# A change to a kernel

A Trainium2 kernel in Tile. Each change is traced through the code before it is run; then its result is given, and at the end why.

## The inputs

From the reference program:

~~~python
D_MODEL = 2048
BATCH = 1
SEQ = 512
DEPTH = 1
DEC_BATCH = 8
DEC_SEQ = 1
PAST_LEN = 4096
PAGE_SIZE = 128
MIX_WIDTH = D_MODEL
DN_WIDTH = MIX_WIDTH // 2
DN_HEADS = 8
DN_HEAD_DIM = DN_WIDTH // DN_HEADS
CONV_W = 4
CHUNK = 64
POOL_WIDTH = MIX_WIDTH - DN_WIDTH
POOL_WINDOWS = (2, 4, 8, 16)
N_POOL_GROUPS = len(POOL_WINDOWS)
POOL_GROUP = POOL_WIDTH // N_POOL_GROUPS
POOL_BUF = max(POOL_WINDOWS) - 1
D_FF = -(-8 * D_MODEL // (3 * 256)) * 256
IN_COLS = 4 * DN_WIDTH + 2 * DN_HEADS + POOL_WIDTH
EPS = 1e-6
kernel_name = "hymba_gdn_pool_decoder_step"
_drawn_inputs = setup_inputs
def setup_inputs(seed: int = 0) -> dict:
    key = jax.random.key(seed)
    ks = jax.random.split(key, 20)
    f32 = jnp.float32
    def nrm(k, shape, scale):
        return jax.random.normal(k, shape, f32) * scale
    x_prompt = nrm(ks[0], (BATCH, SEQ, D_MODEL), 1.0)
    x_sample = nrm(ks[1], (DEC_BATCH, DEC_SEQ, D_MODEL), 1.0)
    state_delta = nrm(ks[2], (DEPTH, DEC_BATCH, DN_HEADS, DN_HEAD_DIM, DN_HEAD_DIM), DN_HEAD_DIM ** -0.5)
    state_conv = nrm(ks[3], (DEPTH, DEC_BATCH, CONV_W - 1, 3 * DN_WIDTH), 1.0)
    state_pool = nrm(ks[4], (DEPTH, DEC_BATCH, POOL_BUF, POOL_WIDTH), 1.0)
    norm_mix = 1.0 + nrm(ks[5], (DEPTH, D_MODEL), 0.02)
    w_in = nrm(ks[6], (DEPTH, D_MODEL, IN_COLS), D_MODEL ** -0.5)
    conv_w = nrm(ks[7], (DEPTH, CONV_W, 3 * DN_WIDTH), CONV_W ** -0.5)
    a_log = jnp.log(jax.random.uniform(ks[8], (DEPTH, DN_HEADS), f32, 1.0, 16.0))
    dt = jnp.exp(jax.random.uniform(ks[9], (DEPTH, DN_HEADS), f32, math.log(1e-3), math.log(1e-1)))
    dt_bias = dt + jnp.log(-jnp.expm1(-dt))
    dn_norm = 1.0 + nrm(ks[10], (DEPTH, DN_HEAD_DIM), 0.02)
    w_pool = nrm(ks[11], (DEPTH, N_POOL_GROUPS, POOL_GROUP, POOL_GROUP), POOL_GROUP ** -0.5)
    pool_scale = 1.0 + nrm(ks[12], (DEPTH, POOL_WIDTH), 0.1)
    w_out = nrm(ks[13], (DEPTH, MIX_WIDTH, D_MODEL), (2 * DEPTH * MIX_WIDTH) ** -0.5)
    norm_ffn = 1.0 + nrm(ks[14], (DEPTH, D_MODEL), 0.02)
    w_gate_up = nrm(ks[15], (DEPTH, D_MODEL, 2 * D_FF), D_MODEL ** -0.5)
    w_down = nrm(ks[16], (DEPTH, D_FF, D_MODEL), (2 * DEPTH * D_FF) ** -0.5)
    norm_final = 1.0 + nrm(ks[17], (D_MODEL,), 0.02)
    return {"x_prompt": x_prompt, "x_sample": x_sample,
            "state_delta": state_delta, "state_conv": state_conv, "state_pool": state_pool,
            "norm_mix": norm_mix, "w_in": w_in, "conv_w": conv_w, "a_log": a_log,
            "dt_bias": dt_bias, "dn_norm": dn_norm, "w_pool": w_pool, "pool_scale": pool_scale,
            "w_out": w_out, "norm_ffn": norm_ffn, "w_gate_up": w_gate_up, "w_down": w_down,
            "norm_final": norm_final}
def setup_inputs(seed=0):
    import zlib
    import numpy as np
    out = dict(_drawn_inputs(seed))
    spreads = {}
    factors = {'dn_norm': 8.0, 'norm_ffn': 5.457, 'norm_final': 2.816}
    for name, (base, spread) in spreads.items():
        noise = np.random.default_rng([zlib.crc32(name.encode()), seed]).standard_normal(out[name].shape)
        drawn = base * np.exp(spread * noise) if base else spread * noise
        out[name] = __import__('jax').numpy.asarray(drawn.astype(out[name].dtype))
    for name, factor in factors.items():
        out[name] = (out[name] * factor).astype(out[name].dtype)
    return out
~~~

## The kernel

This version passes the check below. Parts that the changes do not touch are left out, as marked.

~~~python
from contextlib import ExitStack
import concourse.bass as bass
import concourse.tile as tile
from concourse import mybir
from concourse._compat import with_exitstack
from concourse.masks import make_identity
F32 = mybir.dt.float32
F32R = mybir.dt.float32r
I32 = mybir.dt.int32
AF = mybir.ActivationFunctionType
ALU = mybir.AluOpType
AX = mybir.AxisListType
PSUM = bass.MemoryType.PSUM
DRAM = bass.MemoryType.DRAM
P = 128
D = 2048
KT = D // P
NB = 8
SEQ = 512
NTOK = NB + SEQ
# ... lines 21 to 24 left out
EPS = 1e-6
POOLBUF = 15
CHUNKS = ((0, 264), (264, 520))
HALF = NTOK // 2
FP = FT // 2
SIZES = (7, 7, 8)
HG = 8
BUFS = {
    "ext": 2, "y": 1, "ys": 2, "g3": 3, "junk": 1, "ss": 2, "rr": 2, "nb": 1, "u": 1, "tm": 2, "xt_": 1, "uu": 2,
    "qts": 1, "fq": 2, "aq": 1, "vs": 1, "R": 2, "W": 2, "S": 2, "so": 2, "ro": 2, "s0": 2, "s2": 1, "kd": 4, "st": 2,
}
SKEW = 3
AHEAD = 2000
# ... lines 38 to 40 left out
    def add(self, task, track=0, delay=0):
# ... lines 42 to 56 left out
def decoder_kernel(ctx, tc, x_prompt, x_sample, state_delta, state_conv, state_pool, norm_mix, w_in,
# ... lines 58 to 61 left out
    te, act, dve, pool, sp = nc.tensor, nc.scalar, nc.vector, nc.gpsimd, nc.sync
    const = ctx.enter_context(tc.tile_pool(name="const", bufs=1))
    dram = ctx.enter_context(tc.tile_pool(name="dram", bufs=1, space=DRAM))
    ps_mm = ctx.enter_context(tc.tile_pool(name="ps_mm", bufs=3, space=PSUM))
    ps_dn = ctx.enter_context(tc.tile_pool(name="ps_dn", bufs=5, space=PSUM))
    wpl = ctx.enter_context(tc.tile_pool(name="wpl", bufs=3))
    xs_ = ExitStack()
    xpl = xs_.enter_context(tc.tile_pool(name="xpl", bufs=1))
    mpl = ctx.enter_context(tc.tile_pool(name="mpl", bufs=1, side="right"))
    c1s = ExitStack()
    c1 = c1s.enter_context(tc.tile_pool(name="c1", bufs=1, side="right"))
    def pst():
        return ps_dn.tile([P, 512], F32, tag="dn", name="dn")
    ident = const.tile([P, P], F32, name="ident")
    make_identity(nc, ident)
    ones = const.tile([P, P], F32, name="ones")
    pool.memset(ones, 1.0)
    triu = c1.tile([P, P], F32, name="triu")
    pool.affine_select(out=triu, in_=ones, compare_op=ALU.is_ge, fill=0.0, base=0,
                       pattern=[[1, P]], channel_multiplier=-1)
    stril = c1.tile([P, P], F32, name="stril")
    pool.affine_select(out=stril, in_=ones, compare_op=ALU.is_gt, fill=0.0, base=0,
                       pattern=[[-1, P]], channel_multiplier=1)
    mneg = c1.tile([P, P], F32, name="mneg")
# ... lines 86 to 88 left out
    striu = c1.tile([P, P], F32, name="striu")
    pool.affine_select(out=striu, in_=ones, compare_op=ALU.is_gt, fill=0.0, base=0,
                       pattern=[[1, P]], channel_multiplier=-1)
    i32 = c1.tile([P, 32], F32, name="i32")
    s32 = c1.tile([P, 32], F32, name="s32")
    for q in range(4):
        r = slice(32 * q, 32 * q + 32)
        pool.tensor_copy(i32[r, :], ident[r, r])
# ... lines 97 to 100 left out
    pool.memset(epst, EPS)
    xh = xpl.tile([P, KT, NTOK], F32R, name="xh")
    xl = xpl.tile([P, KT, NTOK], F32R, name="xl")
    mixa = mpl.tile([P, 8, NTOK], F32, name="mixa")
    mixb = mpl.tile([P, 8, NTOK], F32, name="mixb")
    mix = [mixa[:, k, :] for k in range(8)] + [mixb[:, k, :] for k in range(8)]
    xhk = [xh[:, k, :] for k in range(KT)]
    xlk = [xl[:, k, :] for k in range(KT)]
    xs_d = dram.tile([KT, P, NTOK], F32, name="xs_d")
    h_d = dram.tile([KT, P, NTOK], F32, name="h_d")
    a_d = dram.tile([FP, P, 8, HALF], F32, name="a_d")
    weave = Weave()
    def granule(view, k0, n, mcols, parts=None):
        raw = wpl.tile([P, HG * P], F32, tag="raw", name="raw")
        hi = wpl.tile([P, HG * P], F32R, tag="hi", name="hi")
        lo = wpl.tile([P, HG * P], F32R, tag="lo", name="lo")
        f = n * mcols
        def load():
            sp.dma_start(raw[:, :f].rearrange("p (k c) -> p k c", k=n), view[:, k0:k0 + n, :])
        def cut(eng):
            if eng is act:
                act.copy(hi[:, :f], raw[:, :f])
            else:
                dve.tensor_tensor(lo[:, :f], raw[:, :f], hi[:, :f].bitcast(F32), op=ALU.subtract)
        if parts is None:
            with tc.high_priority(offset=AHEAD):
# ... lines 127 to 129 left out
        else:
            parts.append((load, cut))
        return (hi[:, :f].rearrange("p (k c) -> p k c", k=n),
                lo[:, :f].rearrange("p (k c) -> p k c", k=n))
    def weights(view, K, parts=None):
# ... lines 135 to 138 left out
        for n in sizes:
            hi, lo = granule(view, k0, n, P, parts)
# ... lines 141 to 144 left out
    def accumulators():
        return [ps_mm.tile([P, c1 - c0], F32, tag="mm", name="mm") for c0, c1 in CHUNKS]
    def step(acc, w, hi, lo, ci, k):
        c0, c1 = CHUNKS[ci]
        wh, wl = w[k]
        te.matmul(acc[ci], wh, hi[k][:, c0:c1], start=(k == 0), stop=False)
        te.matmul(acc[ci], wh, lo[k][:, c0:c1], start=False, stop=False)
        te.matmul(acc[ci], wl, hi[k][:, c0:c1], start=False, stop=(k == len(w) - 1))
    def product(w, hi, lo, evict, acc=None, done=0, skew=SKEW):
        K = len(w)
        acc = acc or accumulators()
        def finish(ci):
            with tc.high_priority(offset=AHEAD):
                evict(ci, *CHUNKS[ci], acc[ci])
        for i in range(K + skew):
            if i < K:
                if i >= done:
                    step(acc, w, hi, lo, 0, i)
                if i == K - 1:
                    finish(0)
            if i >= skew:
                step(acc, w, hi, lo, 1, i - skew)
# ... lines 167 to 170 left out
    def split(hi, lo, src):
        act.copy(hi, src)
        dve.tensor_tensor(lo, src, hi.bitcast(F32), op=ALU.subtract)
    def part(hk, half, k0=0, k1=8):
        return (mixa, mixb)[hk][:, k0:k1, HALF * half:HALF * half + HALF]
    def subtract(dst, a, b, eng=dve):
        n = dst.shape[1]
        for r in (slice(0, n // 2), slice(n // 2, n)):
            eng.tensor_tensor(dst[:, r, :], a[:, r, :], b[:, r, :], op=ALU.subtract)
    def mixed(k0, k1):
        b11, t1, b21, b22 = (part(hk, half, k0, k1) for hk in range(2) for half in range(2))
        subtract(b22, b22, t1)
        subtract(b21, b21, b22)
        subtract(t1, b22, b11, pool)
    def pow_mhalf(out, src):
        n = src.shape[0]
        pool.tensor_tensor(out, src, mhalf[:n, :src.shape[1]], op=ALU.pow)
    def rsqrt_wide(r, v, t):
        act.activation(t, v, AF.Sqrt)
        dve.reciprocal(r, t)
        dve.tensor_tensor(t, v, r, op=ALU.mult)
        dve.tensor_tensor(t, t, r, op=ALU.mult)
        dve.tensor_scalar(t, t, -0.5, 1.5, op0=ALU.mult, op1=ALU.add)
        dve.tensor_tensor(r, r, t, op=ALU.mult)
    def win_view(c0):
# ... lines 196 to 202 stand in the diff
    def nmix(k):
        return prm[:, 96 + k:97 + k]
    def nffn(k):
        return prm[:, 112 + k:113 + k]
    def nfin(k):
        return prm[:, 128 + k:129 + k]
    def pscale(k):
        return prm[:, 144 + k:145 + k]
    dnw = prm[:, 152:153]
    with tc.tile_pool(name="ph0", bufs=2) as ph0, tc.high_priority(offset=10 * AHEAD), tc.manual_schedule():
        pr1 = ph0.tile([P, P], F32, name="pr1", bufs=1)
# ... lines 214 to 220 stand in the diff
            return slice(NB + P * (ti - 1), NB + P * ti) if ti else slice(0, NB)
        def square_sums(ti, eng, cols=slice(0, D), j=0):
            src, out = xts[ti][:, cols], ss0[:, 2 * ti + j:2 * ti + j + 1]
            sq = ph0.tile([P, D], mybir.dt.bfloat16, name=f"sq{j}", bufs=1)[:, :src.shape[1]]
            if eng is act:
                act.activation(sq, src, AF.Square, accum_out=out)
            else:
                dve.scalar_tensor_tensor(sq, src, 1.0, src, op0=ALU.mult, op1=ALU.mult, accum_out=out)
        def roots(ti, parts=1):
            s, r = ss0[:, 2 * ti:2 * ti + 1], rs0[:, ti:ti + 1]
            if parts == 2:
                dve.tensor_tensor(s, s, ss0[:, 2 * ti + 1:2 * ti + 2], op=ALU.add)
            dve.tensor_scalar(s, s, 1.0 / D, EPS, op0=ALU.mult, op1=ALU.add)
            pow_mhalf(r, s)
        def spread(ti):
            dg = ph0.tile([P, P], F32, name="dg")
            dve.tensor_scalar(dg, ident, rs0[:, ti:ti + 1], None, op0=ALU.mult)
            pb = pst()
            te.matmul(pb[:, :P], ones, dg, start=True, stop=True)
            return pb
        def rows(ti, pb):
            dve.tensor_copy(rb[:, span(ti)], pb[:, :P])
        class Block:
            def __init__(self, ti, kg):
                self.ti, self.kg = ti, kg
                self.half = (mixa, mixb)[kg // 2]
                self.raw = self.half[:, 4 * (kg % 2):4 * (kg % 2) + 4, span(ti)]
                self.hi = xh[:, 4 * kg:4 * kg + 4, span(ti)]
                self.lo = xl[:, 4 * kg:4 * kg + 4, span(ti)]
            def turn(self):
                self.pt = pt = pst()
                for kk in range(4):
                    k = 4 * self.kg + kk
                    te.transpose(pt[:, kk * P:(kk + 1) * P], xts[self.ti][:, k * P:(k + 1) * P], ident)
            def fetch(self):
# ... lines 256 to 264 stand in the diff
                eng.tensor_tensor(self.lo, self.xm, self.hi.bitcast(F32), op=ALU.subtract)
        def load_x(ti):
            sp.dma_start(xts[ti], x_prompt[0][P * (ti - 1):P * ti, :])
        load_x(1)
        sp.dma_start(pr1[96:112, :], norm_mix[0].rearrange("(t p) -> t p", p=P))
        sp.dma_start(pr1[112:128, :], norm_ffn[0].rearrange("(t p) -> t p", p=P))
        sp.dma_start(pr1[0:96, :], conv_w[0].rearrange("i (t p) -> (i t) p", p=P))
        load_x(2)
        sp.dma_start(xts[0], x_sample.rearrange("b s (k p) -> (b s k) p", p=P))
        parts = []
# ... lines 275 to 284 stand in the diff
        sp.dma_start(pr2[24:25, :], dn_norm[0:1, :])
        sp.dma_start(adt[:, 0:H], a_log[0:1, :].broadcast_to([P, H]))
        sp.dma_start(adt[:, H:2 * H], dt_bias[0:1, :].broadcast_to([P, H]))
        pool.affine_select(out=sel, in_=ones[:, 0:NB], compare_op=ALU.is_ge, fill=0.0, base=0,
                           pattern=[[-KT, NB]], channel_multiplier=1)
        pool.affine_select(out=sel, in_=sel, compare_op=ALU.is_ge, fill=0.0, base=KT - 1,
                           pattern=[[KT, NB]], channel_multiplier=-1)
        ptp = pst()
        te.transpose(ptp[:, 0:128], pr1, ident)
        dve.tensor_copy(prm[:, 0:128], ptp[:, 0:128])
        acc_first, acc_second = accumulators(), accumulators()
        B = [Block(ti, kg) for ti in (1, 2) for kg in range(4)]
        B += [Block(ti, kg) for ti, kg in ((3, 0), (3, 1), (4, 0), (4, 1), (3, 2), (4, 2), (3, 3), (4, 3))]
        def first(ci, k0, k1):
            for k in range(k0, k1):
                step(acc_first, w_first, xhk, xlk, ci, k)
        def second(ci, k0, k1):
            for k in range(k0, k1):
                step(acc_second, w_second, xhk, xlk, ci, k)
# ... lines 304 to 436 stand in the diff
    HB = H * NB
    u_d = dram.tile([HB, P], F32, name="u_d")
    kns = const.tile([P, H, NB], F32, name="kns")
    sgb = const.tile([P, 2, H, NB], F32, name="sgb")
    with ExitStack() as p1:
        p1.enter_context(tc.manual_schedule(engines={mybir.EngineType.PE}))
        gt = p1.enter_context(tc.tile_pool(name="gt", bufs=1))
        d1 = p1.enter_context(tc.tile_pool(name="d1", bufs=1))
        def d1tile(tag, shape, name, dtype=F32):
            return d1.tile(shape, dtype, tag=tag, name=name, bufs=BUFS[tag])
# ... lines 447 to 452 left out
                        x[1] += n
                        return x[0][:, x[1] - n:x[1]]
                raise ValueError(n)
            return take
        gcs = gt.tile([P, NCH, H], F32, name="gcs")
        negc = gt.tile([P, NCH, H], F32, name="negc")
        edec = gt.tile([P, NCH, H], F32, name="edec")
        egl = gt.tile([P, NCH, H], F32, name="egl")
# ... lines 461 to 466 stand in the diff
                pa = pst()[:32, :c1 - c0]
                for k in range(KT):
                    te.matmul(pa, wba[:, k, :], xh[:, k, c0:c1], start=(k == 0), stop=False)
# ... lines 470 to 476 stand in the diff
                te.transpose(pt[:, 32 * c:32 * c + 32], bas[:, NB + P * c:NB + P * (c + 1)], ident[:32, :32])
            pt2 = pst()
            te.transpose(pt2[:NB, 0:32], bas[:, 0:NB], ident[:32, :32])
            bt2 = take(160).rearrange("p (c j) -> p c j", c=5)
            dve.memset(bt2[:, 4, :], 0.0)
            dve.tensor_copy(bt2[:, 0:4, :], pt[:, 0:128].rearrange("p (c j) -> p c j", c=4))
            dve.tensor_copy(bt2[:NB, 4, :], pt2[:NB, 0:32])
            bt = take(80).rearrange("p (c j) -> p c j", c=5)
# ... lines 485 to 497 left out
            dve.tensor_tensor(ax, bt[:, :, 8:16], db.rearrange("p (o h) -> p o h", o=1).broadcast_to([P, 5, H]),
# ... lines 499 to 512 left out
            dve.scalar_tensor_tensor(gtok, ax, -1.0, al.rearrange("p (o h) -> p o h", o=1).broadcast_to([P, 5, H]),
# ... lines 514 to 519 left out
            te.matmul(pg[:, 64:96], ones, g4, start=True, stop=True)
# ... lines 521 to 536 left out
            dve.tensor_tensor(ds_, es.rearrange("p a (h o) -> p (a h) o", o=1).broadcast_to([NB, 2 * H, NB]),
                              ident[:NB, :NB].rearrange("p (o b) -> p o b", o=1).broadcast_to([NB, 2 * H, NB]),
# ... lines 539 to 541 left out
            te.matmul(pe_[:, 0:128], ones[:NB, :], ds_.rearrange("p a b -> p (a b)"), start=True, stop=True)
# ... lines 543 to 545 left out
        ccs = gt.tile([P, NB, 24], F32, name="ccs")
        ccp = gt.tile([P, 3, 24], F32, name="ccp")
        pcs = gt.tile([P, NB, 8], F32, name="pcs")
# ... lines 549 to 552 left out
        def load_rows(rows, tags):
            out = []
            r0 = 0
            for tag in tags:
                n = min(rows.shape[0] - r0, SEQ)
                if n < P:
                    nt = d1tile(tag, [P, P], "nt")
                    sp.dma_start(nt[:n, :], rows[r0:r0 + n, :])
                    out.append((r0, [nt[:n, :]]))
                else:
                    n = n // P * P
                    nt = d1tile(tag, [P, NCH, P], "nt")
                    sp.dma_start(nt[:, :n // P, :], rows[r0:r0 + n, :].rearrange("(j p) c -> p j c", p=P))
# ... lines 566 to 568 left out
        def turned(dst, pieces):
            for r0, tiles in pieces:
                pt = pst()
                n = 0
                for t in tiles:
                    m = t.shape[0]
                    te.transpose(pt[:, n:n + m], t, ident[:m, :m])
                    n += m
                dve.tensor_copy(dst[:, r0:r0 + n], pt[:, :n])
                yield 1
        def states():
            take = scratch("u", "nb")
            sct = take(576).rearrange("p (b i t) -> p b i t", b=NB, i=3)
            conv_rows = load_rows(state_conv[0].rearrange("b i (t p) -> (b i t) p", p=P), ("uu", "R"))
            pool_rows = load_rows(state_pool[0].rearrange("b j (t p) -> (b j t) p", p=P), ("uu", "xt_", "R"))
# ... lines 584 to 586 left out
            for i in range(3):
                wv = prm[:, i * 24:(i + 1) * 24].rearrange("p (t o) -> p t o", o=1).broadcast_to([P, 24, NB])
# ... lines 589 to 621 left out
            return a.rearrange("p (c j) -> p c j", c=NCH)
        def bc3(a):
            return a.rearrange("p (c o) -> p c o", o=1).broadcast_to([P, NCH, P])
        def ck(c):
            return slice(P * c, P * (c + 1))
        def qkv_tile(sec, h, out, w=None, acc=None, done=0):
            t = sec * 8 + h
            ext = d1tile("ext", [P, 3 + SEQ], "ext")
# ... lines 630 to 639 stand in the diff
                for ci, (c0, c1) in enumerate(CHUNKS):
                    evict(ci, c0, c1, acc[ci])
            y = d1tile("y", [P, SEQ], "y")
            dve.tensor_scalar(y, ext[:, 0:SEQ], cw(0, t), None, op0=ALU.mult)
            for i in range(1, 4):
                dve.scalar_tensor_tensor(y, ext[:, i:i + SEQ], cw(i, t), y, op0=ALU.mult, op1=ALU.add)
            act.activation(out, y, AF.Silu)
            pool.tensor_copy(ccp[:, :, t], ext[:, SEQ:SEQ + 3])
        def decay(h):
            gcb = d1tile("g3", [P, SEQ], "gcb")
            sp.dma_start(gcb, gcr_d[h:h + 1, :].broadcast_to([P, SEQ]))
            dm = d1tile("g3", [P, SEQ], "dm")
            for c in range(NCH):
                dve.scalar_tensor_tensor(dm[:, ck(c)], gcb[:, ck(c)], gcs[:, c, h:h + 1], mneg,
                                         op0=ALU.subtract, op1=ALU.min)
# ... lines 655 to 660 left out
        def keys(h):
            kT, nn = mixb[:, h % 4, 0:SEQ], mixb[:, 4 + h % 4, 0:SEQ]
# ... lines 663 to 668 left out
            for c in range(NCH):
                te.transpose(ktp[:, ck(c)], kT[:, ck(c)], ident)
            ss = d1tile("ss", [P, NCH], "ss")
            squares(ktp, ss)
            dve.tensor_scalar(ss, ss, EPS, None, op0=ALU.add)
            rr = d1tile("rr", [P, NCH], "rr")
            pow_mhalf(rr, ss)
# ... lines 676 to 686 left out
            for q in range(4):
                r = slice(32 * q, 32 * q + 32)
                sp.dma_start(nd_d[h, q].rearrange("c s j -> s c j"), nn3[r, :, r])
            for q in range(4):
                r = slice(32 * q, 32 * q + 32)
                pool.memset(nn3[r, :, r], 0.0)
        def eliminate(b):
            hs = slice(4 * b, 4 * b + 4)
# ... lines 695 to 700 left out
            for t in range(31, 0, -1):
# ... lines 702 to 704 left out
                dve.tensor_tensor(tv, nb[:, 0:t, t:t + 1].broadcast_to([64, t, w]),
                                  u[:, t:t + 1, t:32].broadcast_to([64, t, w]), op=ALU.mult)
                dve.tensor_tensor(u[:, 0:t, t:32], u[:, 0:t, t:32], tv, op=ALU.subtract)
# ... lines 708 to 712 left out
        def delta(h, qT, vT):
            kT, nn, kd = mixb[:, h % 4, 0:SEQ], mixb[:, 4 + h % 4, 0:SEQ], kds[h]
# ... lines 715 to 719 left out
            qts = d1tile("qts", [P, SEQ], "qts")
            dve.tensor_tensor(qts, qT, gcb, op=ALU.mult)
# ... lines 722 to 725 left out
            act.copy(xt_, xp)
            qtp = pst()
            for c in range(NCH):
                te.transpose(qtp[:, ck(c)], qT[:, ck(c)], ident)
            ss = d1tile("ss", [P, NCH], "ss")
            squares(qtp, ss)
            dve.tensor_scalar(ss, ss, EPS, None, op0=ALU.add)
            fq = d1tile("fq", [P, NCH], "fq")
            pow_mhalf(fq, ss)
# ... lines 735 to 738 left out
            for it in range(3):
# ... lines 740 to 742 left out
                nxt = d1tile("uu", [P, SEQ], "uu")
# ... lines 744 to 753 left out
                if it == 1:
                    vtp = pst()
                    for c in range(NCH):
                        te.transpose(vtp[:, ck(c)], vT[:, ck(c)], ident)
# ... lines 758 to 762 left out
            for c in range(NCH):
# ... lines 764 to 776 left out
                act.copy(W, wp[:, 0:P])
# ... lines 778 to 783 left out
                else:
                    dve.scalar_tensor_tensor(S2, S, egl[:, c, h:h + 1], dp[:, 0:P], op0=ALU.mult, op1=ALU.add)
                    te.matmul(op_[:, ck(c)], qts[:, ck(c)], S, start=True, stop=False)
# ... lines 787 to 795 left out
            dve.tensor_scalar(so, so, 1.0 / P, EPS, op0=ALU.mult, op1=ALU.add)
            pow_mhalf(ro, so)
# ... lines 798 to 801 left out
        def gate(h, on):
            otp = pst()
            for c in range(NCH):
                te.transpose(otp[:, ck(c)], on[:, ck(c)], ident)
            yield 1
            dve.scalar_tensor_tensor(mix[h][:, NB:NTOK], otp, dnw, mix[h][:, NB:NTOK], op0=ALU.mult, op1=ALU.mult)
        smp = {}
        def sample_norms():
# ... lines 810 to 812 left out
            dve.tensor_tensor(ys, ccs.rearrange("p b t -> p t b"),
                              prm[:, 72:96].rearrange("p (t o) -> p t o", o=1).broadcast_to([P, 24, NB]), op=ALU.mult)
            dve.tensor_tensor(ys, ys, scv, op=ALU.add)
            act.activation(kqs[:, :, :, 1], ys[:, 0:8, :], AF.Silu)
            act.activation(kqs[:, :, :, 0], ys[:, 8:16, :], AF.Silu)
            act.activation(vsm, ys[:, 16:24, :], AF.Silu)
            kk, qq = kqs[:, :, :, 0], kqs[:, :, :, 1]
            sq = take(192).rearrange("p (a h b) -> p a h b", a=3, h=H)
            pool.tensor_tensor(sq[:, 0], kk, kk, op=ALU.mult)
            pool.tensor_tensor(sq[:, 1], qq, qq, op=ALU.mult)
            pool.tensor_tensor(sq[:, 2], kk, qq, op=ALU.mult)
            yield 8
            pn = pst()
            te.matmul(pn[:, 0:192], ones, sq.rearrange("p a h b -> p (a h b)"), start=True, stop=True)
            nv = take(128)
            dve.tensor_scalar(nv, pn[:, 0:128], EPS, None, op0=ALU.add)
# ... lines 829 to 833 left out
            dve.tensor_tensor(kns, kk, rn[:, 0:64].rearrange("p (h b) -> p h b", h=H), op=ALU.mult)
            smp["kq"] = take(2 * HB)
        def sample_product(h):
            pk = pst()
            for hf in range(2):
                s0 = d1tile("uu", [P, 4, P], "s0")
# ... lines 840 to 845 left out
        def sample_out():
# ... lines 847 to 856 left out
            dve.tensor_tensor(us, vv, ks, op=ALU.subtract)
# ... lines 858 to 865 left out
            te.matmul(po[:, 0:HB], ones, t1, start=True, stop=True)
            ov, ro = take(HB), take(HB)
            dve.tensor_scalar(ov, po[:, 0:HB], 1.0 / P, EPS, op0=ALU.mult, op1=ALU.add)
            rsqrt_wide(ro, ov, take(HB))
            dve.tensor_tensor(ro, ro, qs, op=ALU.mult)
            dve.scalar_tensor_tensor(mixa[:, :, 0:NB], ro.rearrange("p (h b) -> p h b", h=H), dnw, mixa[:, :, 0:NB],
                                     op0=ALU.mult, op1=ALU.mult)
            pu = pst()
            te.transpose(pu[:HB, 0:P], us, ident)
# ... lines 875 to 878 left out
        def conv_out():
            for half in range(2):
                pt = pst()
                te.transpose(pt[:96, 0:P], ccs[:, 4 * half:4 * half + 4, :].rearrange("p b t -> p (b t)"), ident)
                st = d1tile("st", [P, P], "st")
                dve.tensor_copy(st[:96, :], pt[:96, 0:P])
                for b in range(4):
                    act.dma_start(nc_sample[0, 4 * half + b, 2, :].rearrange("(t p) -> t p", p=P),
                                 st[24 * b:24 * b + 24, :])
                yield 1
            pt = pst()
            te.transpose(pt[:72, 0:P], ccp.rearrange("p j t -> p (j t)"), ident)
            st = d1tile("st", [P, P], "st")
            dve.tensor_copy(st[:72, :], pt[:72, 0:P])
            sp.dma_start(nc_prompt[0, 0].rearrange("j (t p) -> (j t) p", p=P), st[:72, :])
# ... lines 894 to 900 stand in the diff
            gi = t // 2
            win = 2 << gi
            w = weights(win_view(4112 + t * P), KT)
            pe0 = d1tile("s0", [P, 528], "pe0")
# ... lines 905 to 914 stand in the diff
            d = 1
            while d < win:
                lo = 15 - (win - 2 * d)
                nxt = d1tile("g3", [P, 528], "pes")
                dve.tensor_tensor(nxt[:, lo:527], cur[:, lo:527], cur[:, lo - d:527 - d], op=ALU.add)
                cur = nxt
                d *= 2
            dve.tensor_tensor(cur[:, 15:15 + win - 1], cur[:, 15:15 + win - 1], rcnt[:, gi, 0:win - 1], op=ALU.mult)
            pw = d1tile("s2", [P, NTOK], "pw")
            dve.scalar_tensor_tensor(pw[:, NB:NTOK], cur[:, 15:527], 1.0 / win, pe0[:, 15:527],
                                     op0=ALU.mult, op1=ALU.subtract)
            dve.tensor_tensor(pw[:, 0:NB], spv[:, :, t], pcs[:, :, t], op=ALU.add)
            dve.scalar_tensor_tensor(pw[:, 0:NB], pw[:, 0:NB], 1.0 / win, pcs[:, :, t],
                                     op0=ALU.mult, op1=ALU.subtract)
            hi, lo = operands(t)
            split(hi, lo, pw)
        def pool_mix(gi, dh, dl):
            hi, lo = granule(wpv[:, gi], 0, 2, 256)
            yield 1
            for mo in range(2):
                w = [(hi[:, k, mo * P:(mo + 1) * P], lo[:, k, mo * P:(mo + 1) * P]) for k in range(2)]
                m = 8 + 2 * gi + mo
                for ci, (c0, c1) in enumerate(CHUNKS):
                    acc = {ci: pst()[:, :c1 - c0]}
                    for k in range(2):
                        step(acc, w, dh, dl, ci, k)
                    with tc.high_priority(offset=AHEAD):
                        act.activation(mix[m][:, c0:c1], acc[ci], AF.Copy, scale=pscale(m - 8))
                    yield 1
        def pool_out():
            pt = pst()
            te.transpose(pt[:64, 0:P], pcs.rearrange("p b t -> p (b t)"), ident)
            st = d1tile("st", [P, P], "st")
            dve.tensor_copy(st[:64, :], pt[:64, 0:P])
# ... lines 949 to 951 left out
            pt = pst()
            te.transpose(pt[:120, 0:P], pcp.rearrange("p j t -> p (j t)"), ident)
            st = d1tile("st", [P, P], "st")
            dve.tensor_copy(st[:120, :], pt[:120, 0:P])
            sp.dma_start(np_prompt[0, 0].rearrange("j (t p) -> (j t) p", p=P), st[:120, :])
        def qv_tiles(h):
            utf = utfs[h % 2].rearrange("p a c j -> p (a c) j")
            for q in range(4):
                r = slice(32 * q, 32 * q + 32)
# ... lines 961 to 967 left out
        for b in range(2):
            for h in range(4 * b, 4 * b + 4):
                qkv_tile(1, h, mixb[:, h % 4, 0:SEQ],
                         *{0: (w_first, acc_first, KT), 1: (w_second, acc_second, 8)}.get(h, ()))
# ... lines 972 to 986 left out
        def operands(t):
            gi = t // 2
            if gi not in splits:
                tags = ("ext", "ext") if gi == 3 else (("aq", "vs"), ("qts", "xt_"))[gi % 2]
                dh = [d1tile(x, [P, NTOK], "dh", F32R) for x in tags]
                dl = [d1tile("kd", [P, NTOK], "dl", F32R) for _ in range(2)]
# ... lines 993 to 1000 left out
        subtract(part(0, 1), part(0, 1), part(0, 0))
        for k in order[:14]:
            split(xhk[k], xlk[k], mix[k])
        w = weights(w_out[0].rearrange("(k p) c -> p k c", p=P)[:, :, 8 * P:9 * P], KT)
        acc_out = [ps_mm.tile([P, HALF], F32, tag="mm", name="mm") for _ in range(3)]
        def step_out(i, half):
            k = order[i]
            (wh, wl), c = w[k], slice(HALF * half, HALF * half + HALF)
            acc = acc_out[2 if half else k // 8]
            start, stop = i == 0 or not half and i == 8, i == KT - 1 or not half and i == 7
            te.matmul(acc, wh, xhk[k][:, c], start=start, stop=False)
            te.matmul(acc, wh, xlk[k][:, c], start=False, stop=False)
            te.matmul(acc, wl, xhk[k][:, c], start=False, stop=stop)
        for i in range(KT + SKEW):
            if i == 14:
                weave.finish(1)
                for k in order[14:]:
                    split(xhk[k], xlk[k], mix[k])
            if i < KT:
# ... lines 1020 to 1026 left out
    def stacked(name, bufs=1, side="left"):
        stack = ExitStack()
        return stack, stack.enter_context(tc.tile_pool(name=name, bufs=bufs, side=side, reuse_waits="tile"))
# ... lines 1030 to 1034 left out
    sqa = p2a.tile([P, NTOK], F32, name="sqa")
    rb2 = p2a.tile([P, NTOK], F32, name="rb2")
# ... lines 1037 to 1041 left out
    forms = {"B11": (xh[:, 0:8, 0:HALF], xl[:, 0:8, 0:HALF]), "B21": (xh[:, 8:16, 0:HALF], xl[:, 8:16, 0:HALF]),
             "B22": (xh[:, 8:16, HALF:], xl[:, 8:16, HALF:]), "T1": (xh[:, 0:8, HALF:], xl[:, 0:8, HALF:]),
# ... lines 1044 to 1049 left out
    fb = mixb.rearrange("p k c -> p (k c)")
    quarters = mixa[:, 0:4, :].rearrange("p k c -> p (k c)").rearrange("p (q c) -> p q c", q=8)
    rows = [mix[m] for m in (4, 5, 10, 11, 12, 13, 14, 15)]
    def load_raw(src, t=None):
        if t is None:
            t = wpl.tile([P, HG * P], F32, tag="raw", name="raw")
# ... lines 1056 to 1058 left out
    def cut_raw(raw, pool_=wpl):
        n = raw.shape[1]
        hi = pool_.tile([P, HG * P], F32R, tag="hi", name="hi")[:, :n]
        lo = pool_.tile([P, HG * P], F32R, tag="lo", name="lo")[:, :n]
        act.copy(hi, raw)
        dve.tensor_tensor(lo, raw, hi.bitcast(F32), op=ALU.subtract)
        return [x.rearrange("p (k c) -> p k c", c=P) for x in (hi, lo)]
    def passes(acc, w, form, start=True, stop=True, ks=None):
        (wh, wl), (xf, xg) = w, forms[form]
        for k in ks or range(wh.shape[1]):
            te.matmul(acc, wh[:, k, :], xf[:, k, :], start=start and k == 0, stop=False)
            te.matmul(acc, wh[:, k, :], xg[:, k, :], start=False, stop=False)
            te.matmul(acc, wl[:, k, :], xf[:, k, :], start=False, stop=stop and k == wh.shape[1] - 1)
    class Pair:
        def __init__(self, view, out):
            self.view, self.out, self.raw, self.w, self.bank, self.between = view, out, {}, {}, {}, {}
        def load(self, name, t=None):
            self.raw[name] = load_raw(self.view(int(name[1]) - 1, int(name[2]) - 1), t)
        def cut(self, name, pool_=wpl):
            self.w[name] = cut_raw(self.raw[name], pool_)
        def add(self, name):
            r = self.raw
            a, b, dst, op = {"S3": ("A11", "A21", "A21", ALU.subtract), "S2": ("A22", "S3", "A22", ALU.subtract),
                             "S1": ("S2", "A11", "A11", ALU.add), "S4": ("A12", "S2", "A12", ALU.subtract)}[name]
# ... lines 1083 to 1093 left out
        def combine(self, n):
            m1, u2, u3 = (cm[:, q, :] for q in range(3))
            b = self.bank
            if n == "M1":
                act.copy(m1, b[n])
# ... lines 1099 to 1109 left out
        def plain(self, hook):
# ... lines 1111 to 1115 left out
            for i in range(2):
                act.copy(cm[:, i, :], a[i])
# ... lines 1118 to 1157 left out
    def gate_out(i, half, a, b):
        c = slice(HALF * half, HALF * half + HALF)
        dve.tensor_tensor(sg[:, i, c], a, b, op=ALU.add)
        act.activation(sg[:, i, c], sg[:, i, c], AF.Silu)
# ... lines 1162 to 1170 left out
    def to_dram(fp):
        q = quarters
        pool.tensor_tensor(q[:, 4:8:2, :], q[:, 1:4:2, :], q[:, 0:2, :], op=ALU.subtract)
        pool.tensor_tensor(q[:, 5, :], q[:, 3, :], q[:, 4, :], op=ALU.subtract)
# ... lines 1175 to 1194 left out
    def roots(half):
        pn = pst()
        for j, t0 in enumerate((0, P, HALF - P)):
            te.matmul(pn[:, 2 * j:2 * j + 2], sqa[:, HALF * half + t0:HALF * half + t0 + P], ones[:, 0:2],
                      start=True, stop=True)
        sv = p2a.tile([P, 3], F32, tag="sv", name="sv")
        rv = p2a.tile([P, 3], F32, tag="rv", name="rv")
        dve.tensor_scalar(sv, pn[:, 0:6].rearrange("p (j o) -> p j o", o=2)[:, :, 0], 1.0 / D, EPS,
                          op0=ALU.mult, op1=ALU.add)
        pow_mhalf(rv, sv)
        return rv
# ... lines 1206 to 1210 left out
    def spread(half, dg):
        pb = pst()[:, :HALF]
        te.matmul(pb, ones, dg, start=True, stop=True)
        act.copy(rb2[:, HALF * half:HALF * half + HALF], pb)
# ... lines 1215 to 1218 left out
    def normed(hk, half, k0, k1, eng=dve):
        x, rb = part(hk, half, k0, k1), rb2[:, HALF * half:HALF * half + HALF]
# ... lines 1221 to 1225 left out
        hi, lo = forms[name]
# ... lines 1227 to 1282 left out
    for half, c in enumerate(halves):
# ... lines 1284 to 1325 left out
        dve.tensor_tensor(x, x, acc, op=ALU.add)
# ... lines 1327 to 1333 left out
    for half in range(2):
# ... lines 1335 to 1421 left out
    def second(step):
        if step == 0:
            gu[2].load("A22")
            cut_form("T4", part(1, 0))
            gu[2].load("A21", fb[:, 0:1024])
        elif step == 1:
            gu[2].load("A12")
        elif step == 2:
            gu[2].cut("A11")
            gu[2].add("S3")
        elif step == 3:
            gu[2].cut("A22")
        else:
            gu[2].cut("S3")
            gu[2].add("S2")
# ... lines 1437 to 1440 left out
    def fetch(name, part_):
        n = SIZES[part_]
        staged[name] = []
        for r in range(0, n, 2):
            k = min(2, n - r)
            if part_ == 0:
                st = rows[len(spare) % len(rows)]
                spare.append(name)
            else:
                st = stage[-1][1].tile([P, NTOK], F32, tag="st", name="st", bufs=7)
            st = st.rearrange("p (k c) -> p k c", k=2)[:, 0:k, :]
            fp = sum(SIZES[:part_]) + r
            pool.dma_start(st, a_d[fp:fp + k, :, QUARTER.index(name), :].rearrange("k p c -> p k c"))
            staged[name].append((r, st))
# ... lines 1455 to 1457 left out
        hi, lo = forms[name]
# ... lines 1459 to 1463 left out
    def squares(now=False):
        if ready and (now or ready[0][3] < clock[0]):
            m, c0, c1, _ = ready.pop(0)
            x = mix[m][:, c0:c1]
            first = m == 2 * ORDER[0]
# ... lines 1469 to 1477 left out
    def down_pair(part_, mp):
        q0, q1 = sum(SIZES[:part_]), sum(SIZES[:part_ + 1])
        def out(i, half, a, b):
            m, c0 = 2 * mp + i, HALF * half
# ... lines 1482 to 1490 left out
    ORDER = (3, 2, 5, 6, 7, 4, 0, 1)
# ... lines 1492 to 1496 left out
    def turn(events, p, r21, part_=0):
        for x in events:
            if x[0] == "+":
                p.load(x[1:], r21 if x == "+A21" else None)
            elif x[0] in "A-":
                p.cut(x.strip("-"))
            elif x[0] == "S":
                p.add(x)
            elif x[0] == "<":
                fetch(x[1:], part_)
            else:
                fill(x, part_)
# ... lines 1509 to 1548 left out
    def tokens(t, r, kgs=range(4)):
# ... lines 1550 to 1552 left out
        for kg in kgs:
            pt = pst()[:NT]
# ... lines 1555 to 1637 left out
~~~

## The check

Each version is built for the chip and then run in the instruction-level simulator with its race detector on. The run must end, and the outputs must be finite and agree with the reference within bounds. A version can fail by a data race, a semaphore race, a deadlock, NaN or inf, wrong values, a read of memory that it has not written, or a refusal by the build. The simulator fills memory that was never written with NaN and refuses most reads of bytes that still belong to an earlier tile. Tile gives a tile its slot at its first write; tiles of one tag take their slots in the order in which the code first writes them, while other ready work may be reordered; a deadlock over slots is found when the kernel is built.

## Change 1, to the kernel above

~~~diff
--- before.py
+++ after.py
@@ -196,7 +196,7 @@
         return w_in[0].rearrange("(k p) c -> p k c", p=P)[:, :, c0:c0 + P]
     prm = const.tile([P, 160], F32, name="prm")
     wba_raw = c1.tile([P, KT, 16], F32, name="wba_raw")
-    wba = c1.tile([P, KT, 32], F32R, name="wba")
+    rb = c1.tile([P, NTOK], F32, name="rb")
     adt = c1.tile([P, 2 * H], F32, name="adt")
     def cw(i, t):
         return prm[:, i * 24 + t:i * 24 + t + 1]
@@ -214,7 +214,6 @@
         pr2 = ph0.tile([32, P], F32, name="pr2", bufs=1)
         ss0 = ph0.tile([P, 10], F32, name="ss0", bufs=1)
         rs0 = ph0.tile([P, 8], F32, name="rs0", bufs=1)
-        rb = ph0.tile([P, NTOK], F32, name="rb", bufs=1)
         sel = ph0.tile([P, NB], F32, name="sel", bufs=1)
         xts = [ph0.tile([P, D if ti else P], F32, name=f"xt{ti}", bufs=1) for ti in range(5)]
         def span(ti):
@@ -256,9 +255,9 @@
                 act.copy(self.raw, self.pt.rearrange("p (k c) -> p k c", k=4))
             def norm(self):
                 self.xm = ph0.tile([P, 4, P], F32, name="xm", bufs=4)
-                for kk in range(4):
-                    dve.scalar_tensor_tensor(self.xm[:, kk, :], self.raw[:, kk, :], nmix(4 * self.kg + kk),
-                                             rb[:, span(self.ti)], op0=ALU.mult, op1=ALU.mult)
+                w = prm[:, 96 + 4 * self.kg:100 + 4 * self.kg].rearrange("p (k o) -> p k o", o=1)
+                dve.tensor_tensor(self.xm, self.pt.rearrange("p (k c) -> p k c", k=4), w.broadcast_to([P, 4, P]),
+                                  op=ALU.mult)
             def high(self):
                 act.copy(self.hi, self.xm)
             def low(self, eng):
@@ -275,10 +274,10 @@
         w_first = weights(win_view(1024), KT, parts)
         w_second = weights(win_view(1024 + P), KT, parts)
         parts[0][0]()
+        parts[1][0]()
         load_x(3)
-        parts[1][0]()
+        parts[2][0]()
         load_x(4)
-        parts[2][0]()
         sp.dma_start(wba_raw, w_in[0].rearrange("(k p) c -> p k c", p=P)[:, :, 4096:4112])
         sp.dma_start(pr2[0:16, :], norm_final.rearrange("(t p) -> t p", p=P))
         sp.dma_start(pr2[16:24, :], pool_scale[0].rearrange("(t p) -> t p", p=P))
@@ -304,133 +303,96 @@
         def spill(kg):
             half, r = (mixa, mixb)[kg // 2], slice(4 * (kg % 2), 4 * (kg % 2) + 4)
             sp.dma_start(xs_d[4 * kg:4 * kg + 4].rearrange("k p c -> p k c"), half[:, r, :])
-        square_sums(1, act, slice(0, D // 2), 0)
-        square_sums(1, dve, slice(D // 2, D), 1)
-        B[0].turn()
-        B[1].turn()
-        B[0].fetch()
-        roots(1, 2)
-        B[1].fetch()
-        square_sums(0, act, slice(0, P))
-        square_sums(2, act)
-        B[2].turn()
-        pb = spread(1)
-        rows(1, pb)
-        B[3].turn()
-        B[2].fetch()
-        sb = ph0.tile([P, P], F32, name="sb", bufs=1)
-        dve.tensor_scalar(sb, ones, ss0[:, 0:1], None, op0=ALU.mult)
-        B[0].norm()
-        roots(2)
-        pb = pst()
-        te.matmul(pb[:, :NB], sb, sel, start=True, stop=True)
-        dve.tensor_scalar(rb[:, 0:NB], pb[:, :NB], 1.0 / D, EPS, op0=ALU.mult, op1=ALU.add)
-        pow_mhalf(rb[:, 0:NB], rb[:, 0:NB])
-        B[3].fetch()
-        pt0 = pst()
-        te.transpose(pt0[:, 0:P], xts[0], ident)
+        def cut_weights(i):
+            parts[i][1](act)
+            parts[i][1](dve)
+        def samples():
+            pt0 = pst()
+            te.transpose(pt0[:, 0:P], xts[0], ident)
+            v = pt0[:, 0:P].rearrange("p (b k) -> p k b", k=KT)
+            xms = ph0.tile([P, KT, NB], F32, name="xms", bufs=1)
+            dve.tensor_tensor(xms, v, prm[:, 96:112].rearrange("p (k o) -> p k o", o=1).broadcast_to([P, KT, NB]),
+                              op=ALU.mult)
+            act.copy(xh[:, :, 0:NB], xms)
+            for half in range(2):
+                act.copy((mixa, mixb)[half][:, :, 0:NB], v[:, 8 * half:8 * half + 8, :])
+            dve.tensor_tensor(xl[:, :, 0:NB], xms, xh[:, :, 0:NB].bitcast(F32), op=ALU.subtract)
+        def sample_roots():
+            square_sums(0, act, slice(0, P))
+            sb = ph0.tile([P, P], F32, name="sb", bufs=1)
+            dve.tensor_scalar(sb, ones, ss0[:, 0:1], None, op0=ALU.mult)
+            pb = pst()
+            te.matmul(pb[:, :NB], sb, sel, start=True, stop=True)
+            dve.tensor_scalar(rb[:, 0:NB], pb[:, :NB], 1.0 / D, EPS, op0=ALU.mult, op1=ALU.add)
+            pow_mhalf(rb[:, 0:NB], rb[:, 0:NB])
+        for i in range(4):
+            B[i].turn()
+        LOW = (dve, pool, pool, dve, dve, pool, dve, pool)
+        for i in range(4):
+            B[i].norm()
+            B[i].fetch()
+            B[i].high()
+            if i:
+                B[i - 1].low(LOW[i - 1])
         B[4].turn()
-        B[1].norm()
-        B[0].high()
-        for half in range(2):
-            act.copy((mixa, mixb)[half][:, :, 0:NB],
-                     pt0[:, 0:P].rearrange("p (b k) -> p k b", k=KT)[:, 8 * half:8 * half + 8, :])
+        samples()
+        B[4].norm()
+        B[4].high()
+        B[3].low(LOW[3])
+        B[4].low(LOW[4])
         B[5].turn()
-        pb = spread(2)
+        cut_weights(0)
         B[4].fetch()
-        B[2].norm()
-        B[1].high()
-        B[0].low(pool)
-        B[5].fetch()
-        B[6].turn()
-        B[3].norm()
-        B[1].low(pool)
-        B[2].high()
-        rows(2, pb)
-        B[6].fetch()
-        B[7].turn()
-        B[3].high()
-        B[7].fetch()
-        B[4].norm()
-        B[3].low(pool)
-        B[2].low(dve)
-        parts[0][1](act)
-        B[5].norm()
-        B[4].high()
-        B[4].low(pool)
-        B[5].high()
-        xms = ph0.tile([P, KT, NB], F32, name="xms", bufs=1)
-        for half in range(2):
-            r = slice(8 * half, 8 * half + 8)
-            dve.tensor_tensor(xms[:, r, :], (mixa, mixb)[half][:, :, 0:NB],
-                              prm[:, 96 + 8 * half:104 + 8 * half].rearrange("p (k o) -> p k o", o=1)
-                              .broadcast_to([P, 8, NB]), op=ALU.mult)
-        dve.tensor_tensor(xms, xms, rb[:, 0:NB].rearrange("p (o b) -> p o b", o=1).broadcast_to([P, KT, NB]),
-                          op=ALU.mult)
-        act.copy(xh[:, :, 0:NB], xms)
-        parts[0][1](dve)
-        B[6].norm()
-        B[6].high()
-        B[5].low(pool)
-        dve.tensor_tensor(xl[:, :, 0:NB], xms, xh[:, :, 0:NB].bitcast(F32), op=ALU.subtract)
-        first(0, 0, 4)
-        square_sums(3, act)
-        roots(3)
-        for i in range(8, 12):
-            B[i].turn()
-        pb3 = spread(3)
-        B[7].norm()
-        parts[1][1](act)
-        B[7].high()
-        B[6].low(pool)
-        parts[1][1](dve)
-        B[7].low(dve)
-        rows(3, pb3)
-        B[8].fetch()
-        B[9].fetch()
+        for i in (5, 6, 7):
+            if i < 7:
+                B[i + 1].turn()
+            B[i].norm()
+            B[i].high()
+            B[i].low(LOW[i])
+            B[i].fetch()
+            if i == 5:
+                first(0, 0, 4)
+        first(0, 4, 8)
+        cut_weights(1)
+        B[8].turn()
+        first(0, 8, 12)
+        B[9].turn()
+        first(0, 12, 16)
+        sample_roots()
+        square_sums(1, act)
+        roots(1)
+        cut_weights(2)
+        for i in range(8, 16):
+            B[i].norm()
+            B[i].high()
+            B[i].fetch()
+            if i + 2 < 16:
+                B[i + 2].turn()
+            B[i].low((dve, pool)[i % 2])
+            if i == 8:
+                second(0, 0, 8)
+                parts[3][0]()
+            if i == 10:
+                first(1, 0, 4)
+                square_sums(2, act)
+                roots(2)
+                cut_weights(3)
+            if i == 12:
+                first(1, 4, 8)
+                second(0, 8, 12)
+            if i == 13:
+                square_sums(3, act)
+                roots(3)
+                second(0, 12, 16)
         square_sums(4, act)
-        B[10].fetch()
-        B[8].norm()
-        B[8].high()
-        B[9].norm()
         roots(4)
-        B[12].turn()
-        first(0, 4, 8)
-        parts[2][1](act)
-        B[11].fetch()
-        B[9].high()
-        pb4 = spread(4)
-        B[13].turn()
-        B[8].low(pool)
-        parts[2][1](dve)
-        rows(4, pb4)
-        B[9].low(pool)
-        first(0, 8, 12)
-        B[12].fetch()
-        B[13].fetch()
-        first(0, 12, 16)
-        for i in range(10, 19):
-            if i < 16:
-                B[i].norm()
-            if i + 4 < 16:
-                B[i + 4].turn()
-                B[i + 4].fetch()
-            if i == 11:
-                second(0, 0, 4)
-            if i == 13:
-                second(0, 4, 8)
-            if 11 <= i < 17:
-                B[i - 1].high()
-            if 12 <= i < 18:
-                B[i - 2].low((dve, pool, pool)[i % 3])
-            if i in (14, 16, 17, 18):
-                first(1, 4 * (i - 15) if i > 14 else 0, 4 * (i - 14) if i > 14 else 4)
-        split(wba[:, :, 0:16], wba[:, :, 16:32], wba_raw)
-        for kg in (2, 3, 0, 1):
+        first(1, 8, 12)
+        for ti in range(1, 4):
+            rows(ti, spread(ti))
+        first(1, 12, 16)
+        rows(4, spread(4))
+        for kg in range(4):
             spill(kg)
-        parts[3][0]()
-        parts[3][1](act)
-        parts[3][1](dve)
         ptq = pst()
         te.transpose(ptq[:, 0:25], pr2[:25, :], ident[:25, :25])
         dve.tensor_copy(prm[:, 128:153], ptq[:, 0:25])
@@ -461,6 +423,8 @@
         btok = gt.tile([P, 5, H], F32, name="btok")
         gcr_d = dram.tile([H, SEQ], F32, name="gcr_d")
         def gates():
+            wba = d1tile("uu", [P, KT, 32], "wba", F32R)
+            split(wba[:, :, 0:16], wba[:, :, 16:32], wba_raw)
             take = scratch("aq", "g3")
             bas = d1tile("s0", [32, NTOK], "bas")
             for c0, c1 in CHUNKS:
@@ -470,7 +434,7 @@
                     te.matmul(pa, wba[:, k, :], xl[:, k, c0:c1], start=False, stop=(k == KT - 1))
                     if k % 4 == 3:
                         yield 1
-                dve.tensor_copy(bas[:, c0:c1], pa)
+                dve.tensor_tensor(bas[:, c0:c1], pa, rb[:32, c0:c1], op=ALU.mult)
             yield 2
             pt = pst()
             for c in range(NCH):
@@ -630,10 +594,10 @@
             pool.memset(ext[:, 0:3], 0.0)
             def evict(ci, c0, c1, acc):
                 if ci == 0:
-                    act.copy(ext[:, 3:3 + 256], acc[:, NB:264])
-                    act.copy(ccs[:, :, t], acc[:, 0:NB])
+                    dve.tensor_tensor(ext[:, 3:3 + 256], acc[:, NB:264], rb[:, NB:264], op=ALU.mult)
+                    dve.tensor_tensor(ccs[:, :, t], acc[:, 0:NB], rb[:, 0:NB], op=ALU.mult)
                 else:
-                    act.copy(ext[:, 3 + 256:3 + 512], acc)
+                    dve.tensor_tensor(ext[:, 3 + 256:3 + 512], acc, rb[:, c0:c1], op=ALU.mult)
             if done < KT:
                 product(w or weights(win_view(sec * 1024 + h * P), KT), xhk, xlk, evict, acc, done)
             else:
@@ -894,7 +858,8 @@
         def z_tile(h):
             w = weights(win_view(3072 + h * P), KT)
             def evict(ci, c0, c1, acc):
-                act.activation(mix[h][:, c0:c1], acc, AF.Silu)
+                dve.tensor_tensor(mix[h][:, c0:c1], acc, rb[:, c0:c1], op=ALU.mult)
+                act.activation(mix[h][:, c0:c1], mix[h][:, c0:c1], AF.Silu)
             product(w, xhk, xlk, evict)
         wpv = w_pool[0].rearrange("g (k p) c -> p g k c", p=P)
         def pool_tile(t, operands):
@@ -905,10 +870,10 @@
             pool.memset(pe0[:, 0:15], 0.0)
             def evict(ci, c0, c1, acc):
                 if ci == 0:
-                    act.copy(pe0[:, 15:15 + 256], acc[:, NB:264])
-                    act.copy(pcs[:, :, t], acc[:, 0:NB])
+                    dve.tensor_tensor(pe0[:, 15:15 + 256], acc[:, NB:264], rb[:, NB:264], op=ALU.mult)
+                    dve.tensor_tensor(pcs[:, :, t], acc[:, 0:NB], rb[:, 0:NB], op=ALU.mult)
                 else:
-                    act.copy(pe0[:, 15 + 256:15 + 512], acc)
+                    dve.tensor_tensor(pe0[:, 15 + 256:15 + 512], acc, rb[:, c0:c1], op=ALU.mult)
             product(w, xhk, xlk, evict)
             pool.tensor_copy(pcp[:, :, t], pe0[:, 512:527])
             cur = pe0
~~~

### Trace

**Step 1. The hunks in order.**
- `rb` [P, 520] F32 moves from `ph0` to `c1`, and `wba` leaves `c1`.
- `norm` now reads PSUM `self.pt` times the norm weight, with no `rb`.
- Loads: `parts[1][0]` and `parts[2][0]` are issued earlier among the `load_x` calls.
- The body of phase 0 is rewritten. It touches the "dn" banks, `xm`, `xh`, `xl`, `acc_first`, `acc_second`, and the wpl tags "raw", "hi" and "lo". `parts[3]` is loaded at i == 8 and cut at i == 10; `second(0, 8, 12)` and `second(0, 12, 16)` are new.
- `gates`: `wba` takes the tag "uu", and `bas` is scaled by `rb[:32]`.
- The evictions in `qkv_tile`, `z_tile` and `pool_tile` multiply by `rb` on the Vector engine.

**Step 2. `rb` and `wba` space and lifetime.** `wba` was 16 × 32 × 4 = 2048 B, and `rb` is 520 × 4 = 2080 B, so `c1` grows by 32 B while `ph0` loses the 2080 B of `rb`. In `gates`, `wba` is 2048 B in "uu", whose `[P, SEQ]` F32 tile is also 2048 B. Its writer `split(wba[:, :, 0:16], ...)` stands before the first matmul. `wba_raw` remains in `c1`, as does `rb`. Nothing is unwritten here.

**Step 3. Is deferring the row scale correct?** The projection is linear in each token column, and `rb` holds the column's scale on every partition (`ones` against the diagonal `dg`). `rows` covers 8:136, 136:264, 264:392 and 392:520, and `sample_roots` covers 0:8. The evictions scale 8:264, 0:8 and 264:520. In `bas`, rows 0:16 and 16:32 are both scaled, so their sum scales too. `pe0` and `pcs` get the same factor. The algebra holds.

**Step 4. Operands of the new instructions.** `norm` has one tensor input in PSUM and one in SBUF; the PSUM page of the Trainium skill allows one PSUM input to a VectorE instruction. Output `xm` is in SBUF. The evictions have the same form. `low` on `pool` takes only `xm` and `hi`, both SBUF. `norm` on the Vector engine and `fetch` on the Scalar engine read one bank, but they belong to one tile, and the framework orders two engines on a bank of one tensor. Legal.

**Step 5. "dn" banks, five of them.** `ptp` takes one and B[0] to B[3] take four. B[4].turn needs `ptp`'s bank, freed by the copy into `prm`. `pt0` needs B[0]'s, whose `norm` and `fetch` precede it. B[5] takes B[1]'s. In the late loop, at i = 8, B[8] and B[9] are live and B[10] is added. No bank waits on a later reader. `xm` with four buffers has at most two or three live blocks.

**Step 6. First trips of the products.** `first(0, 0, 4)` reads k 0..3, columns 0:264: `samples()`, B[0] and B[4], all written by the i == 5 trip. Its weights are `parts[0]`, cut before. `first(0, 8, 16)` needs B[2], B[3], B[6], B[7] and `parts[1]`; these are ready. `second(0, 0, 8)` at i == 8 follows `cut_weights(2)`. These are ordered.

**Step 7. Does `parts[3]` have a slot at i == 10?** `wpl` has `bufs=3`, and each granule takes one tile of "raw", "hi" and "lo". A granule holds at most `HG` = 8 k-blocks, so the two weights of K = 16 take at least four granules. The body of `weights` is partly left out, but the printed uses agree with four: `parts[0..3]`, 8 blocks each.
- `parts[0]`: w_first k 0..7, hi slot 0.
- `parts[1]`: w_first k 8..15, slot 1.
- `parts[2]`: w_second k 0..7, slot 2.
- `parts[3]`: w_second k 8..15, needs a freed slot.

"raw" slot 0 is free after `cut_weights(0)`, so the load at i == 8 goes ahead. The write `act.copy(hi[:, :f], ...)` of `parts[3]` is different, because it needs a "hi" tile whose every reader has been issued and finished. Last readers:
- slot 0: `first(1, 4, 8)`, written at i == 12;
- slot 1: `first(1, 12, 16)`, after the loop;
- slot 2: chunk 1 of w_second, later in `product`.

All three are live at i == 10.

**Step 8. Can the matmuls of `first(1, 4, 8)` overtake that copy?** They read `xh` and `xl`, k 4..7, columns 264:520. Those are kg = 1 of tokens 3 and 4: B[9] and B[11]. `B[11].high()` is `act.copy(self.hi, self.xm)` in trip i = 11. The Scalar engine's order is: B[10].high, B[10].fetch, `square_sums(2, act)`, cut of `parts[3]`, B[11].high. The phase runs under `tc.manual_schedule()`, which keeps the written order, and the Trainium skill describes the ScalarE queue as strict FIFO. The chain is:
- cut of `parts[3]` waits for `first(1, 4, 8)` to release slot 0;
- `first(1, 4, 8)` waits for B[11].high;
- B[11].high stands behind the cut on the same engine.

That is a closed cycle. The Vector engine's `lo` cut has the same slot need. The removed code had `parts[3][1](act)` after the i = 18 trip, beyond `first(1, 12, 16)`, so slot 0 was already released; the move takes away that ordering.

**Step 9. `second` against its consumer.** `qkv_tile` for head 1 still gets `(w_second, acc_second, 8)`, a line the diff leaves alone. `product` runs `if i >= done: step(acc, w, hi, lo, 0, i)` for i = 8..15. The new phase 0 has already run `second(0, 8, 12)` and `second(0, 12, 16)`. With `start=(k == 0)` false, these add a second time, so chunk 0 of head 1's key would count k 8..15 twice. That is a separate error, reachable only if the kernel gets built.

**Step 10. Remaining places.** `roots(1)` uses one full-width sum in column 2, with `parts=1`, so the unused column 3 is never read. `spill` follows every `fetch`. `rows` for 1 to 4 precede the evictions. `z_tile` scales into `mix[h]` and applies Silu in place, with a tracked dependency.

**Step 11. Weighing.** Two faults stand. The slot cycle over "hi" is independent of timing and is met while slots are assigned at the build. The doubled accumulation would show only in a run. The forecast is a deadlock: `parts[3]`'s cut at i == 10 waits for a release that sits behind it.

Verdict before the run: it deadlocks (chance of passing: 3 in 100).

### Result

The version deadlocked.

~~~text
DeadlockException: Deadlock detected!
Tile raw_1028 (needed by I-1031, InstDMACopy from kernel.py::119) is waiting for a slot of tag 'raw' (without tag= or offset=, a tile's tag is its name) of pool 'wpl' (bufs=3); all of that tag's slots are held by raw_151, raw_846, raw_852.
Tile mm_173 (needed by I-595, InstMatmult from kernel.py::150) is waiting for a slot of tag 'mm' (without tag= or offset=, a tile's tag is its name) of pool 'ps_mm' (bufs=3); all of that tag's slots are held by mm_170, mm_171, mm_172.
Tile hi_152 (needed by I-409, InstTensorCopy from kernel.py::122) is waiting for a slot of tag 'hi' (without tag= or offset=, a tile's tag is its name) of pool 'wpl' (bufs=3); all of that tag's slots are held by hi_143, hi_146, hi_149.
If the tiles on a line above must be live at the same time, raise bufs= for their tag or give some of them another tag.
  line 1599, in kernel: with _tile.TileContext(nc) as tc:
~~~

## Trying a fix

Step 7 found it: `hi_152` is `parts[3]`, refused while `hi_143`, `hi_146` and `hi_149` hold `parts[0..2]`. `cut_weights(3)` must follow `first(1, 4, 8)`, yet precede `second(0, 8, 12)`. Step 9's doubled sum also needs `done` = `KT`, with head 1 still entering `product`.

~~~diff
--- before.py
+++ after.py
@@ -377,7 +377,7 @@
                 square_sums(2, act)
                 roots(2)
-                cut_weights(3)
             if i == 12:
                 first(1, 4, 8)
+                cut_weights(3)
                 second(0, 8, 12)
             if i == 13:
@@ -599,5 +599,5 @@
                 else:
                     dve.tensor_tensor(ext[:, 3 + 256:3 + 512], acc, rb[:, c0:c1], op=ALU.mult)
-            if done < KT:
+            if h or done < KT:
                 product(w or weights(win_view(sec * 1024 + h * P), KT), xhk, xlk, evict, acc, done)
             else:
@@ -934,5 +934,5 @@
             for h in range(4 * b, 4 * b + 4):
                 qkv_tile(1, h, mixb[:, h % 4, 0:SEQ],
-                         *{0: (w_first, acc_first, KT), 1: (w_second, acc_second, 8)}.get(h, ()))
+                         *{0: (w_first, acc_first, KT), 1: (w_second, acc_second, KT)}.get(h, ()))
                 if h == 0:
                     weave.add(states())
~~~

At i == 12 blocks 9 and 11 are written, so `first(1, 4, 8)` can finish and free the first "hi" and "lo" slots before the cut. Head 1 then skips chunk 0's products, evicts it, and still computes chunk 1 in `product`. The count of tiles is unchanged. The remaining risk is `wba` in "uu", two slots shared with `states`, whose interleaving with `gates` is left out; a second deadlock could show there. A pass is likelier than not. Chance of passing: 77 in 100.

The patched version deadlocked.

~~~text
DeadlockException: Deadlock detected!
Tile hi_829 (needed by I-832, InstTensorCopy from kernel.py::122) is waiting for a slot of tag 'hi' (without tag= or offset=, a tile's tag is its name) of pool 'wpl' (bufs=3); all of that tag's slots are held by hi_149, hi_152, hi_823.
Tile wba_610 (needed by I-611, InstTensorCopy from kernel.py::172) is waiting for a slot of tag 'uu' of pool 'd1' (bufs=2); all of that tag's slots are held by nt_600, nt_604.
Tile raw_1214 (needed by I-1217, InstDMACopy from kernel.py::119) is waiting for a slot of tag 'raw' (without tag= or offset=, a tile's tag is its name) of pool 'wpl' (bufs=3); all of that tag's slots are held by raw_1004, raw_1010, raw_828.
[cut]
~~~

### A second try, on top of the first

The first fault is gone: `hi_152` is now a holder, and another deadlock shows. `wba_610` wants "uu", `bufs=2`, held by `nt_600` and `nt_604`. `states` loads its conv and pool rows with "uu" as first tag, so these are likely its tiles. Their release waits for PE transposes in `turned`; PE keeps the written order, in which `gates`' matmuls likely stand first and read `wba`. The change set this off by moving `wba` from `c1` into "uu". `hi_829` and `raw_1214` are likely stuck behind PE; the list is cut. One repair is to give `wba` 2048 B outside any tag of `states`. "qts" fits: in print, `delta`, which uses the `egl` declared beside `gates`' results, and the later `operands` take it, with 2080 B. Restoring `wba` to `c1` would cost new space.

~~~diff
--- before.py
+++ after.py
@@ -424,5 +424,5 @@
         gcr_d = dram.tile([H, SEQ], F32, name="gcr_d")
         def gates():
-            wba = d1tile("uu", [P, KT, 32], "wba", F32R)
+            wba = d1tile("qts", [P, KT, 32], "wba", F32R)
             split(wba[:, :, 0:16], wba[:, :, 16:32], wba_raw)
             take = scratch("aq", "g3")
~~~

"qts" has one slot, and `wba` should be its first owner, so the split waits for nobody and PE can run `gates`' matmuls and then the row transposes. `delta` takes the slot only after those matmuls. The tag's 2080 B already cover 2048 B. What remains is a left-out early user of "qts", an early close of `c1` under `rb`, or another fault hidden by the cut list. A pass is likelier than not. Chance of passing: 77 in 100.

The patched version passed the check.

The last run confirms that both slot cycles are gone and the outputs agree. It does not prove the `h or done < KT` hunk alone, nor say anything of a chip, where the patched version was not run. The patch cures the fault and gives up the cut at `i == 10` and `wba`'s place in "uu". That PE reached `gates`' matmuls before the transposes, and that no earlier user held "qts", were guesses at left-out lines. By the code, stopping `second` at k 8 and leaving `done` at 8 would also have removed the doubled sum.

## Why change 1 failed

A tile's first write needs a slot whose earlier uses can finish without that write, or, on an engine that keeps the written order, anything queued behind it. The rule comes from the code's `bufs=` and written order together with the messages. Before the change the cut stood behind its slot's last reader, and `wba` had a tile of its own in `c1`, in no rotation. The same rule decides the second fault: a tile in a shared tag must not be read, on an engine that keeps the written order, ahead of the reads that free its slot.

On a chip. The build stops while the instructions are being ordered, so no program exists and nothing reaches a chip.

The trace in hindsight. The forecast of a deadlock was right. Steps 7 and 8 decided the case and hold: the first message's names settle the count that step 7 took partly from the left-out body of `weights`. Step 2 checked the size and the writer of `wba` in "uu", not that tag's rotation, so step 11's count of two faults was one short: the run of the first try showed a deadlock over "uu". Step 9's doubled sum was never run alone. The patched version lacks it, since `done` is `KT` for head 1.

To carry over. When a cut into a rotating tag is moved earlier under a manual schedule, find the last reader of the slot it reuses, and check that nothing this reader needs waits for the cut, either behind it on the cut's own engine or by way of another engine. When a tile is moved into a shared tag, check its other holders in the same way: a size that fits is not enough.
